# A change to a kernel

A Trainium2 kernel in raw Bass. Each change is traced through the code before it is run; then its result is given, and at the end why.

## The inputs

From the reference program:

~~~python
D_MODEL = 1024
BATCH = 1
SEQ = 256
DEPTH = 2
N_MIXERS = 2
N_POOL_LAYERS = (DEPTH + 1) // 2
N_MOBA_LAYERS = DEPTH // 2
POOL_WINDOWS = (2, 4, 8, 16)
N_POOL_GROUPS = len(POOL_WINDOWS)
POOL_GROUP = D_MODEL // N_POOL_GROUPS
HEAD_DIM = 64
N_HEADS = D_MODEL // HEAD_DIM
MOBA_BLOCK = 256
MOBA_TOPK = 3
Q_CHUNK = 128
NUM_BUCKETS = 32
MAX_DISTANCE = 1024
D_FF = 4 * D_MODEL
EPS = 1e-6
DEPTH_2 = 1
D_CONV = 1024
CONV_K = 31
D_RNN = 1280
LRU_HEADS = 16
LRU_BLOCK = D_RNN // LRU_HEADS
LRU_CONV_K = 4
LRU_C = 8.0
D_FF_2 = ((int(math.ceil(8 * D_MODEL / 3)) + 255) // 256) * 256
IN_SPLITS = (2 * D_CONV, D_RNN, D_RNN, D_MODEL, D_MODEL)
D_IN = sum(IN_SPLITS)
_drawn_inputs = setup_inputs
def setup_inputs(seed=0):
    out = dict(first_inputs(seed))
    for name, value in second_inputs(seed + 1).items():
        if name != "x":
            out[name + "_2"] = value
    return out
def setup_inputs(seed=0):
    import zlib
    import numpy as np
    out = dict(_drawn_inputs(seed))
    spreads = {}
    factors = {'norm_mix': 7.384,
     'norm_mlp': 3.835,
     'pool_scale': 3.608,
     'norm1_g_2': 4.959,
     'b_in_2': 3.388,
     'conv_dw_b_2': 12.495,
     'conv_ln_g_2': 142.965,
     'conv_ln_b_2': 132.477,
     'conv_b_out_2': 92.867,
     'lru_conv_b_2': 12.586,
     'lru_ba_2': 55.546,
     'lru_bx_2': 46.045,
     'norm2_g_2': 17.816,
     'norm_f_g_2': 23.239}
    for name, (base, spread) in spreads.items():
        noise = np.random.default_rng([zlib.crc32(name.encode()), seed]).standard_normal(out[name].shape)
        drawn = base * np.exp(spread * noise) if base else spread * noise
        out[name] = __import__('jax').numpy.asarray(drawn.astype(out[name].dtype))
    for name, factor in factors.items():
        out[name] = (out[name] * factor).astype(out[name].dtype)
    return out
~~~

## The kernel

This version passes the check below. Parts that the changes do not touch are left out, as marked.

~~~python
from contextlib import ExitStack, contextmanager
import math
import numpy as np
import concourse.bass as bass
from concourse import mybir
ALU = mybir.AluOpType
ACT = mybir.ActivationFunctionType
AX = mybir.AxisListType
F32 = mybir.dt.float32
F32R = mybir.dt.float32r
P = 128
SEQ = 256
D = 1024
DC = D // P
FFC = 4 * D // P
RC = 1280 // P
# ... lines 17 to 20 left out
TAPS, RTAPS = 31, 4
UT = 8
PAIR = 2 * UT * P
RAW = 4
HL = 4
LINE, HALF = 128, 16
ROW = 288
HI_LEAD = 4
LO_LEAD = 3
PHASES = [("pool", 2, 8), ("up0", 32, 32), ("down0", 32, 8), ("qkv", 24, 24), ("o", 8, 8),
          ("up1", 32, 32), ("down1", 32, 8), ("glu", 16, 16), ("rx", 10, 10), ("rg", 10, 10),
          ("gates", 8, 20), ("gb", 8, 8), ("ga", 8, 8), ("lru", 10, 8), ("conv", 8, 8),
          ("mix", 8, 8), ("ffn", 44, 44), ("w2", 22, 8)]
GLU_SPLIT = 8
WHOLE = ("rg", "gb", "ga", "lru")
# ... lines 36 to 45 stand in the diff
        units, tiles = units + u, tiles + t
        if name in ACT_READS:
            by_scalar += t
        else:
            by_vector += GLU_SPLIT if name == "glu" else t
    return units
N_UNITS = _phases()
N_PAIRS = N_UNITS // 2
def splits(u):
    return u + 1 - sum(n <= u for n in NATIVE)
def count_of(name, i, j):
    if isinstance(i, int):
        return splits(U0[name] + 8 * i + j)
    return 8 * i + splits(U0[name] + j)
SC1, SH1, G1, SC2, SH2, G2 = range(6)
# ... lines 61 to 65 left out
LRU_TILES, LAST_TILES = second_half(RC), second_half(F2C)
# ... lines 67 to 71 left out
def _columns():
    at = 0
    for name, k in (("c", DC), ("b_mod", 96), ("norm_mix", 16), ("norm_mlp", 16), ("pool_scale", 8),
                    ("norm_final", 8), ("norm1", 8), ("norm2", 8), ("norm_f", 8), ("b_in", 52),
                    ("dw_w", TAPS * DC), ("dw_b", DC), ("ln_g", DC), ("ln_b", DC), ("cb", DC),
                    ("rw", RTAPS * RC), ("rb", RC), ("ba", RC), ("bx", RC), ("lam", RC)):
# ... lines 78 to 81 left out
def gate_tiles():
    return [sorted({r // P for h in range(m * P // 80, (m * P + P - 1) // 80 + 1)
                    for r in range(80 * h, 80 * h + 80)}) for m in range(RC)]
# ... lines 85 to 96 left out
TAPS_AT = {"glu": [0, 0, 0, 0, 1, 1, 1, 1] + 5 * [7] + 3 * [4],
# ... lines 98 to 105 left out
ROWS = 4
# ... lines 107 to 110 left out
ROW_COUNT = [ROWS if g is None else len(kinds) for kinds, g in BATCHES]
MOD_AT = {("up0", 12): HEAD, ("up0", 20): HEAD + 1, ("up0", 28): HEAD + 2}
COLS_AT = {("up0", 14): HEAD, ("up0", 22): HEAD + 1, ("up0", 30): HEAD + 2}
def rows_before(b):
    return sum(ROW_COUNT[:b])
def rows_of(b):
    kinds, g = BATCHES[b]
    return [(kinds, p) for p in range(ROWS)] if g is None else [(8 * kind, g) for kind in kinds]
DOTS = [(base, p) for p in range(4) for base in (8 * G2, 48 + 8 * SC1, 48 + 8 * SH1)] + [(48 + 8 * G2, p) for p in range(4)]
DOTS_AT = {("down0", 8 * p + at): 3 * p + n for p in range(4) for n, at in enumerate((1, 2, 5))}
DOTS_AT.update({("down1", 8 * p): 12 + p for p in range(4)})
# ... lines 122 to 127 left out
def build(nc, weights, w_mod, w_dots, c_row, x_in, vectors, rel_bias, buckets, inv_count, identity, out):
    scratch = nc.dram_tensor("bias_by_distance", [HEADS, 384], F32, kind="Internal").ap()
    with ExitStack() as ctx:
        def sb(name, shape, dt=F32, where=ctx):
            return where.enter_context(nc.sbuf_tensor(name, shape, dt))
        def sem(name):
            return ctx.enter_context(nc.semaphore(name))
        def half_line(name, where=ctx):
            where.enter_context(nc.sbuf_tensor(f"{name}_half_line", [P, HALF], F32, align_bytes=LINE))
        raw = sb("raw", [P, RAW, PAIR])
        w_hi = ctx.enter_context(nc.sbuf_tensor("w_hi", [P, HL, UT * P], F32R, align_bytes=LINE))
        w_lo = sb("w_lo", [P, HL, UT * P], F32R)
        x = sb("x", [P, DC, SEQ])
        half_line("xg_lo")
        xg_lo = sb("xg_lo", [P, DC, ROW], F32R)
        with ExitStack() as part:
            half_line("xg_hi", part)
            xg_hi = sb("xg_hi", [P, DC, ROW], F32R, part)
# ... lines 146 to 159 left out
        acc = sb("acc", [P, SEQ])
        acc2 = sb("acc2", [P, SEQ])
        sq = sb("sq", [P, 2, SEQ])
        ab = sb("ab", [P, 2, SEQ + 2])
        sp = sb("sp", [P, 8, RC])
# ... lines 165 to 206 left out
        with ExitStack() as part:
            RXW = SEQ + RTAPS - 1
            UW = SEQ + TAPS - 1
            rx = sb("rx", [P, RC, RXW], F32, part)
            with ExitStack() as inner:
                half_line("act", inner)
                act_hi = sb("act_hi", [P, RC, SEQ], F32R, inner)
                act_lo = sb("act_lo", [P, RC, SEQ], F32R, inner)
            a2 = sb("a2", [P, RC, SEQ], F32, part)
            sb("behind_a2", [P, RC * SEQ + 2 * HALF], F32, part)
            u = sb("u", [P, DC, UW], F32, part)
            y = sb("y", [P, DC, SEQ], F32, part)
            grg = sb("grg", [P, RC, SEQ], F32, part)
            rt = sb("rt", [P, RC, SEQ], F32, part)
            ig = sb("ig", [P, RC, SEQ], F32, part)
            av = sb("av", [P, RC, SEQ], F32, part)
# ... lines 223 to 230 left out
        four = [ctx.enter_context(nc.psum_tensor(f"bank{b}", [P, 512], F32)) for b in range(4)]
        s_banks = ctx.enter_context(nc.psum_tensor("s_banks", [P, 2, 512], F32))
        banks = four + [s_banks[:, e, :] for e in range(2)] + [ctx.enter_context(nc.psum_tensor(f"bank{b}", [P, 512], F32)) for b in (6, 7)]
        row_banks, col_bank, pool_bank, stat_bank = (banks[4], banks[6]), banks[5], banks[7], banks[6]
        v_bank, t_banks, o_bank = banks[6], (banks[7], banks[6]), banks[3]
# ... lines 236 to 238 left out
        pe_units = sem("pe_units")
        tile_read = sem("tile_read")
# ... lines 241 to 266 left out
        acc_done = sem("acc_done")
        acc2_done = sem("acc2_done")
        xg_hi_done = sem("xg_hi_done")
        xg_lo_done = sem("xg_lo_done")
# ... lines 271 to 293 left out
        act_lo_done = sem("act_lo_done")
# ... lines 295 to 305 left out
        ln_sq, ln_silu, ln_hi, ln_lo = sem("ln_sq"), sem("ln_silu"), sem("ln_hi"), sem("ln_lo")
# ... lines 307 to 311 left out
            return vec[:, VEC[name] + k:VEC[name] + k + n]
        def loop_units(eng, name, step, end=None):
            n = PHASES[[p[0] for p in PHASES].index(name)][1] if end is None else end
            full = n // 8
            if full > 1:
                with eng.Fori(0, full) as i:
                    for j in range(8):
                        step(i, j)
                tail = range(8 * full, n)
            else:
                tail = range(n)
            for v in tail:
                step(v // 8, v % 8)
        def out_bank(name, v):
# ... lines 326 to 334 stand in the diff
                return (banks[4], banks[5], banks[7])[v - 4]
            return banks[(B0[name] + v) % 4]
        def freed(name, v):
            v -= 4
            if v < 0:
                at = [p[0] for p in PHASES].index(name) - 1
                name = PHASES[at][0]
                v += PHASES[at][2]
            if name == "glu" and v >= GLU_SPLIT:
                return u_done, v // 2 + 1
            if name in ACT_READS:
                return act_read, A0[name] + v + 1
            return tile_read, T0[name] + v + 1
        def one(i, k=1):
            return bass.ds(i, k) if not isinstance(i, int) else slice(i, i + k)
# ... lines 350 to 356 left out
        def _(sp):
# ... lines 358 to 369 left out
            def pair(p, s, base=0):
                if not isinstance(p, int):
                    sp.wait_ge(lo_done, 2 * (p - RAW) + 2 - base)
                elif p >= RAW and 2 * (p - RAW) in NATIVE:
                    sp.wait_ge(pe_units, 2 * (p - RAW) + 2)
                elif p >= RAW:
# ... lines 376 to 402 left out
            for p in range(3, U0["qkv"] // 2):
# ... lines 404 to 412 left out
            p0 = U0["qkv"] // 2
            for n in range(12):
                pair_and_pieces(p0 + n)
                if n == 3:
                    sp.wait_ge(pe_units, U0["qkv"])
# ... lines 418 to 423 left out
            loops = (U0["glu"] // 2 - p0) // RAW
            with sp.Fori(0, loops) as i:
# ... lines 426 to 431 left out
            with sp.Fori(0, (N_PAIRS - p0) // RAW) as i:
# ... lines 433 to 439 left out
        def _(pool):
# ... lines 441 to 448 left out
            pool.wait_ge(pe_units, U0["glu"])
# ... lines 450 to 452 left out
        def _(pe):
            def product(dst, slot, s, r_hi, r_lo, start, stop, w=(w_hi, w_lo)):
                by_high(dst, slot, s, r_hi, r_lo, start, w)
                return by_low(dst, slot, s, r_hi, stop, w)
            def by_high(dst, slot, s, r_hi, r_lo, start, w=(w_hi, w_lo)):
                hi = w[0][:, slot, s * P:(s + 1) * P]
                pe.matmul(dst, hi, r_hi, start=start, stop=False, skip_group_check=True)
                pe.matmul(dst, hi, r_lo, start=False, stop=False, skip_group_check=True)
            def by_low(dst, slot, s, r_hi, stop, w=(w_hi, w_lo)):
                lo = w[1][:, slot, s * P:(s + 1) * P]
                return pe.matmul(dst, lo, r_hi, start=False, stop=stop, skip_group_check=True)
            def high_ready(name, i, j):
                pe.wait_ge(hi_done, count_of(name, i, j))
            def low_ready(name, i, j):
                pe.wait_ge(lo_done, count_of(name, i, j))
            def unit_ready(name, i, j):
                high_ready(name, i, j)
                low_ready(name, i, j)
            def row(b, r):
                if r == 0 and b == 1:
                    pe.wait_ge(var_done, 1)
                elif r == 0 and b:
# ... lines 475 to 478 left out
                for k in range(DC):
                    c = k % 4
                    mm = pe.matmul(row_bank[32 * c:32 * c + 32, 0:SEQ], cz[:, k, 31 - r:63 - r],
                                   mod_raw[:, n % SLOTS, SEQ * k:SEQ * (k + 1)], start=r == 0 and k < 4,
                                   stop=r == ROW_COUNT[b] - 1 and k >= 4, tile_position=(0, 32 * c), skip_group_check=True)
                mm.then_inc(mod_rows, 1)
# ... lines 485 to 487 left out
            def cols(b):
# ... lines 489 to 491 left out
                for half in range(2):
                    mm = pe.matmul(col_bank[:, ROWS * half:ROWS * half + ROWS], mod_row[:, b % 2, half * P:(half + 1) * P],
                                   pick[:], start=True, stop=True)
                mm.then_inc(mod_cols, 1)
# ... lines 496 to 500 left out
            def stats(ready, src, at=0, dst=stat_bank):
                pe.wait_ge(*ready)
                pe.matmul(dst[:, at:at + SEQ], ones[:], src[:], start=True, stop=True).then_inc(stat_mm, 1)
            pe.wait_ge(consts, 8)
            pe.wait_ge(c_act, 1)
            def pool_group(g):
                unit_ready("pool", 0, g // 2)
                pe.wait_ge(pool_in, g + 1)
                if g:
                    pe.wait_ge(tile_read, 2 * g)
                for m in (2 * g, 2 * g + 1):
                    for kk in range(2):
                        mm = product(pool_bank[:, SEQ * (m % 2):SEQ * (m % 2 + 1)], g // 2, 2 * (m % 4) + kk, pool_hi[:, 2 * g + kk, :],
                                     pool_lo[:, 2 * g + kk, :], kk == 0, kk == 1, (pool_w_hi, pool_w_lo))
                mm.then_inc(pool_mm, 1)
            def early(g, units=range(4)):
                pe.wait_ge(shift_done, g + 1)
                for j in units:
                    unit_ready("up0", 0, j)
                    for k in (2 * g, 2 * g + 1):
                        pe.wait_ge(xg_lo_done, k + 1)
                        mm = product(out_bank("up0", j)[:, 0:SEQ + 2], (U0["up0"] + j) % HL, k, xg_hi[:, k, 0:SEQ + 2],
                                     xg_lo[:, k, 0:SEQ + 2], k == 0, k == DC - 1)
                    if j == 0 and g in (0, 2):
                        mm.then_inc(pe_units, 1)
                    if g == 3:
                        mm.then_inc(pe_units, 1)
                        if j == 1:
                            stats((acc_done, 8), acc)
            row(0, 0)
            stats((stat_in, 1), acc)
# ... lines 532 to 534 left out
            pe.matmul(banks[0][0:HEADS, 0:384], rbx[:], bkt[:], start=True, stop=True).then_inc(bias_mm, 1)
# ... lines 536 to 554 left out
            pe.wait_ge(bias_cp, 1)
            early(0, (0, 1))
            row(5, 1)
            cols(5)
            pool_group(3)
            row(6, 0)
            early(1, (0, 1))
            row(6, 1)
            cols(6)
            early(0, (2, 3))
            row(7, 0)
            early(1, (2, 3))
            row(7, 1)
            early(2, (0,))
# ... lines 569 to 576 stand in the diff
                    pe.wait_ge(*((mod_read, HEAD), (tile_read, T0["up0"]), (mod_copied, HEAD))[j - 4])
                elif name in ("rx", "conv", "mix") or name == "glu" and 8 * i + j >= 4:
# ... lines 579 to 588 stand in the diff
                    mm = by_low(dst[:, 0:n], (U0[name] + j) % HL, k, r_hi[:, k, 0:n], k == DC - 1)
                mm.then_inc(pe_units, 1)
            def down(name, i, j):
                high_ready(name, i, j)
# ... lines 593 to 599 stand in the diff
                        pe.wait_ge(hid_lo_done, base + k + 1)
                    by_high(dst[:, 0:SEQ], (U0[name] + j) % HL, s, hid_hi[:, k, :], hid_lo[:, k, :], k == 0)
                low_ready(name, i, j)
                for s in range(UT):
                    k = 8 * (j % 4) + s
                    mm = by_low(dst[:, 0:SEQ], (U0[name] + j) % HL, s, hid_hi[:, k, :], k == FFC - 1)
                mm.then_inc(pe_units, 1)
# ... lines 607 to 631 stand in the diff
                            step(i, j)
            up_phase("up0")
            first_down("down0")
            def scores(a):
                pe.wait_ge(qkv_done, 3 * a + 2)
                if a:
                    pe.wait_ge(logit_done, a)
                else:
                    pe.wait_ge(mod_read, len(BATCHES))
                heads = [slice(64 * e, 64 * e + 64) for e in range(2)]
                for e, r in enumerate(heads):
                    pe.matmul(s_banks[:, e, 0:128], qT[r, a % 2, 0:128], kT[r, a % 2, 0:128], start=True, stop=True)
                for e, r in enumerate(heads):
                    mm = pe.matmul(s_banks[:, e, 128:384], qT[r, a % 2, 128:256], kT[r, a % 2, :], start=True, stop=True)
                mm.then_inc(score_done, 1)
# ... lines 647 to 654 left out
            def turn(a):
# ... lines 656 to 658 left out
                for e in range(2):
                    if e == 1:
                        pe.wait_ge(vt_copied, a + 1)
                    for b in range(3):
                        mm = pe.transpose(t_banks[e][:, b * P:(b + 1) * P], probn[:, e, b * P:(b + 1) * P], ident[:])
                    mm.then_inc(pt_done, 1)
            def weigh(a):
                pe.wait_ge(pt_copied, 2 * a + 2)
                if a:
                    pe.wait_ge(o_lo_done, a)
                for e in range(2):
                    dst = o_bank[64 * e:64 * e + 64, :]
                    pe.matmul(dst[:, 0:256], vtok[:, a % 2, 64 * e:64 * e + 64], pT[:, e, 0:256], start=True, stop=False,
                              skip_group_check=True)
                    mm = pe.matmul(dst[:, 128:256], vtok[:, a % 2, 128 + 64 * e:192 + 64 * e], pT[:, e, 256:384],
                                   start=False, stop=True, skip_group_check=True)
                mm.then_inc(pv_done, 1)
            def o_part(j, chunks):
                unit_ready("o", 0, j)
                pe.wait_ge(tile_read, T0["o"] + max(0, j - 3))
                for k in chunks:
                    pe.wait_ge(o_lo_done, k + 1)
# ... lines 681 to 692 stand in the diff
                if a >= 0:
                    scores(a)
                if a >= 1:
                    weigh(a - 1)
                qkv_unit(3 * j + 1)
                if a >= 0:
                    values(a)
                qkv_unit(3 * j + 2)
                if a >= 0:
                    turn(a)
            scores(DC - 1)
            weigh(DC - 2)
            o_part(0, range(0, 6))
            values(DC - 1)
            o_part(1, range(0, 6))
            o_part(2, range(0, 6))
            turn(DC - 1)
            for j in range(3):
                o_part(j, (6,))
            weigh(DC - 1)
            for j in range(8):
                o_part(j, (7,) if j < 3 else range(DC))
            up_phase("up1")
            first_down("down1")
            def native(name, v, src):
                at = U0[name] + v
                slot = (at // 2) % RAW
                pe.wait_ge(landed[slot], 16 * (at // 8 + 1))
                pe.wait_ge(*freed(name, v))
                for k in range(DC):
# ... lines 723 to 739 stand in the diff
                native("rg", v, h32)
            g = 0
            for n, (m, which, k, start, stop) in enumerate(GATES):
                w, s = GATE_AT[n]
                if s == 0:
                    unit_ready("gates", 0, w)
                if start:
                    pe.wait_ge(act_lo_done, max(gate_tiles()[m]) + 1)
                    pe.wait_ge(*freed("gates", g))
                mm = product(out_bank("gates", g)[:, 0:SEQ], (U0["gates"] + w) % HL, s, act_hi[:, k, :], act_lo[:, k, :],
                             start, stop)
                g += stop
                if n == len(GATES) - 1 or GATE_AT[n + 1][1] == 0:
                    mm.then_inc(pe_units, 1)
# ... lines 754 to 757 left out
            def lru(v):
                at, q = U0["lru"] + v, v % 5
                slot = (at // 2) % RAW
                pe.wait_ge(landed[slot], 16 * (at // 8 + 1))
                if v < 5:
                    pe.wait_ge(hb_done, q + 1)
                for s in range(UT):
                    m, k = (s % 4, 2 * q + s // 4) if v < 5 else LRU_TILES[UT * q + s]
                    if k == 0 and (m < 4 or m == 7):
                        pe.wait_ge(*freed("lru", m))
                    mm = pe.matmul(out_bank("lru", m)[:, 0:SEQ], raw[:, slot, ((at % 2) * UT + s) * P:((at % 2) * UT + s + 1) * P],
                                   rt[:, k, :], start=k == 0, stop=k == RC - 1, skip_group_check=True)
                mm.then_inc(pe_units, 1)
            def halves(name, v, per, r_hi, r_lo, ready):
                h, r = v // per, v % per
                high_ready(name, v // 8, v % 8)
                for s in range(UT):
                    k, m = 2 * r + s // 4, 4 * h + s % 4
# ... lines 776 to 782 stand in the diff
                    k, m = 2 * r + s // 4, 4 * h + s % 4
                    mm = by_low(out_bank(name, m)[:, 0:SEQ], (U0[name] + v) % HL, s, r_hi[:, k, :], k == 2 * per - 1)
                mm.then_inc(pe_units, 1)
            for v in range(10):
                lru(v)
                if v == 0:
# ... lines 789 to 802 stand in the diff
            for j in range(4):
                whole("ffn", 5, j, xg_hi, xg_lo, SEQ)
            for v in range(11):
                halves("w2", v, 11, f_hi, f_lo, (f_lo_done, 0))
            for v in range(11, 22):
                high_ready("w2", 0, v)
                for s in range(UT):
                    m, k = LAST_TILES[UT * (v - 11) + s]
                    by_high(banks[m][:, 0:SEQ], (U0["w2"] + v) % HL, s, f_hi[:, k, :], f_lo[:, k, :], k == 0)
                low_ready("w2", 0, v)
                for s in range(UT):
                    m, k = LAST_TILES[UT * (v - 11) + s]
                    mm = by_low(banks[m][:, 0:SEQ], (U0["w2"] + v) % HL, s, f_hi[:, k, :], k == F2C - 1)
                mm.then_inc(pe_units, 1)
            stats((acc_done, 53), acc, dst=banks[0])
        @block.scalar
        def _(act):
            def split(name, i, j):
                at = U0[name] + j + HI_LEAD
                if isinstance(i, int) and (8 * i + at >= N_UNITS or 8 * i + at in NATIVE):
                    return
                slot = (at // 2) % RAW
                act.wait_ge(landed[slot], 16 * i + 16 * (at // 8 + 1))
                if not isinstance(i, int) or 8 * i + at >= U0["up0"] + HL:
                    act.wait_ge(pe_units, 8 * i + at - HL + 1)
                act.activation(pool_w_hi[:, at, :] if name == "pool" and at < 2 else w_hi[:, at % HL, :], raw[:, slot, (at % 2) * UT * P:(at % 2 + 1) * UT * P],
# ... lines 829 to 835 left out
            def mod_work(name, v):
                if (name, v) in MOD_AT:
                    mod_copy(MOD_AT[name, v])
                if (name, v) == ("up0", 16):
# ... lines 840 to 850 left out
            act.activation(sp[:, 0, :], col("lam", 0, RC), ACT.Abs).then_inc(c_act, 1)
# ... lines 852 to 860 left out
            def high_square(g, b):
                act.wait_ge(gain_done, b + 1)
                for m in (2 * g, 2 * g + 1):
                    act.wait_ge(tile_read, m + 1)
                    act.activation(xg_hi[:, m, 0:SEQ], x[:, m, :], ACT.Copy, scale=gain[:, 1, m:m + 1]).then_inc(xg_hi_done, 1)
                for m in (2 * g, 2 * g + 1):
                    if m >= 2:
                        act.wait_ge(acc_done, m - 1)
# ... lines 869 to 892 left out
            def res_square(name, n, i, j, gains, m_end=None):
                m = 2 * i + j
                act.wait_ge(tile_read, 2 * i + (T0[name] + j + 1))
                if name == "down0":
                    act.wait_ge(gain_done, HEAD + 1 + m // 2)
                if gains is not None:
                    act.activation(chunk(xg_hi, m), chunk(x, m), ACT.Copy, scale=gains(m)).then_inc(xg_hi_done, 1)
                if name == "down1":
# ... lines 901 to 904 left out
            def col_at(name, m):
                return vec[:, bass.ds(m + VEC[name], 1)] if not isinstance(m, int) else col(name, m)
            def gain_at(n):
                return lambda m: gain[:, n, one(m)]
            def up(name, i, j):
                act.wait_ge(tile_read, 8 * i + (T0[name] + j + 1))
                base = 0 if name == "up0" else 32
# ... lines 912 to 914 left out
                if isinstance(i, int):
                    mod_work(name, 8 * i + j)
                if name == "up1" or 8 * i + j >= 7:
                    split(name, i, j)
                elif 8 * i + j in (0, 2, 4):
                    split(name, 0, 4 + j // 2)
            def up_phase(name, n):
                unrolled = 32 if name == "up0" else 16
                for v in range(unrolled):
                    if v == 0:
                        root(n)
                        if name == "up0":
# ... lines 927 to 929 left out
                if name == "up1":
                    act.preload_act_table(ACT.Relu)
                    with act.Fori(2, 4) as i:
                        for j in range(8):
                            up(name, i, j)
            def down(name, i, j, n, gains):
                if j % 4 == 3:
                    res_square(name, n, i, j // 4, gains)
                if name == "down0":
                    mod_work(name, 8 * i + j)
                split(name, i, j)
            up_phase("up0", 2)
            for v in range(32):
                down("down0", v // 8, v % 8, 1, gain_at(2))
# ... lines 944 to 957 left out
            def projected(j, part):
                v = 3 * j + part
                act.wait_ge(tile_read, T0["qkv"] + v + 1)
# ... lines 961 to 968 left out
                split("qkv", v // 8, v % 8)
# ... lines 970 to 992 left out
            up_phase("up1", 4)
            loop_units(act, "down1", lambda i, j: down("down1", i, j, 3, lambda m: gain1[:, one(m)]))
            def activate(name, n, k, dst, func, b):
                act.wait_ge(tile_read, T0[name] + n + 1)
                act.activation(dst, ab[:, n % 2, 0:SEQ], func, bias=col("b_in", b)).then_inc(z_done, 1)
            def activate_psum(name, n, dst, func, b):
                act.wait_ge(pe_units, U0[name] + n + 1)
                act.activation(dst, out_bank(name, n)[:, 0:SEQ], func, bias=col("b_in", b)).then_inc(act_read, 1)
            def xb_high(m):
                act.wait_ge(xb_done, m + 1)
                act.activation(act_hi[:, m, :], rx[:, m, RTAPS - 1:], ACT.Copy).then_inc(act_hi_done, 1)
# ... lines 1004 to 1011 left out
            for v in range(16):
# ... lines 1013 to 1019 left out
                if v % 2 == 1:
                    if m >= 2:
                        act.wait_ge(u_done, m - 1)
                    if v < GLU_SPLIT:
                        act.wait_ge(tile_read, T0["glu"] + v + 1)
                        src = ab[:, 1, 0:SEQ]
                    else:
                        act.wait_ge(pe_units, U0["glu"] + v + 1)
                        src = out_bank("glu", v)[:, 0:SEQ]
                    act.activation(sq[:, m % 2, :], src, ACT.Sigmoid, bias=col("b_in", v)).then_inc(z_done, 1)
                elif m >= 1:
                    first_tap(m - 1)
                split("glu", v // 8, v % 8)
            for v in range(10):
# ... lines 1034 to 1036 left out
                for m in range(RC):
# ... lines 1038 to 1042 left out
            act.wait_ge(pe_units, U0["rg"])
            act.activation(h32b[:, :, 0:SEQ], h32[:], ACT.Copy).then_inc(h32_moved, 1)
            for v in range(10, 20):
                for m in range(RC):
# ... lines 1047 to 1053 left out
            for v in range(GATE_UNITS):
                while g < 20 and GATE_DONE[g] == v:
                    m, which = g // 2, g % 2
                    act.wait_ge(pe_units, U0["gates"] + v + 1)
                    act.activation((rt, ig)[which][:, m, :], out_bank("gates", g)[:, 0:SEQ], ACT.Sigmoid,
# ... lines 1059 to 1061 left out
            act.wait_ge(act_read, A0["gates"] + 20)
            for m in range(RC):
                act.activation(av[:, m, :], rt[:, m, :], ACT.Exp, scale=sp[:, 6, m:m + 1]).then_inc(decay_done, 1)
            act.wait_ge(decay_done, RC)
            act.wait_ge(pe_units, U0["gb"])
            act.activation(a2[:], av[:], ACT.Square)
            for m in range(RC):
# ... lines 1069 to 1077 left out
            def ln_activate(m):
                act.activation(y[:, m, :], y[:, m, :], ACT.Silu, bias=col("ln_b", m), scale=col("ln_g", m)).then_inc(ln_silu, 1)
                act.wait_ge(ln_silu, m + 1)
                act.activation(xg_hi[:, m, 0:SEQ], y[:, m, :], ACT.Copy).then_inc(ln_hi, 1)
# ... lines 1082 to 1094 left out
            for m in range(8):
                split("conv", 0, m)
                act.wait_ge(m_done, m + 1)
                act.activation(act_hi[:, m, :], sga[:, m, :], ACT.Copy).then_inc(act_hi_done, 1)
            for m in range(8):
                res_square("mix", 4, 0, m, lambda m: col("norm2", m))
                split("mix", 0, m)
            def ffn(i, j):
                if j % 2 == 0:
                    act.wait_ge(tile_read, 8 * i + (T0["ffn"] + j + 1))
                    act.activation(sq[:, (j // 2) % 2, :], ab[:, 0, 0:SEQ], ACT.Silu).then_inc(f_silu, 1)
                split("ffn", i, j)
            for j in range(8):
                if j == 0:
                    root(8)
                ffn(0, j)
            act.preload_act_table(ACT.Silu)
            with act.Fori(1, 5) as i:
                for j in range(8):
                    ffn(i, j)
            for j in range(4):
                ffn(5, j)
            for v in range(22):
                for m in W2_DONE.get(v, ()):
                    res_square("w2", 5, 0, m, None)
                split("w2", v // 8, v % 8)
            root(9)
        @block.vector
        def _(ve):
# ... lines 1124 to 1128 left out
            def split(name, i, j):
                at = U0[name] + j + LO_LEAD
                if isinstance(i, int) and (8 * i + at >= N_UNITS or 8 * i + at in NATIVE):
                    return
                slot = (at // 2) % RAW
                ve.wait_ge(hi_done, count_of(name, i, j + LO_LEAD))
                hi, lo = (pool_w_hi[:, at, :], pool_w_lo[:, at, :]) if name == "pool" and at < 2 else (w_hi[:, at % HL, :], w_lo[:, at % HL, :])
                ve.tensor_tensor(lo, raw[:, slot, (at % 2) * UT * P:(at % 2 + 1) * UT * P], hi.bitcast(F32), ALU.subtract).then_inc(lo_done, 1)
            def rsqrt(n, dst, first=True):
# ... lines 1138 to 1141 left out
                link(ve.tensor_tensor(dst, newt[:, 1, :], newt[:, 0, :], ALU.mult))
# ... lines 1143 to 1145 left out
            def norm(n, nv, dst, src=stat_bank):
                variance(n, nv, src)
                rsqrt(nv, dst)
# ... lines 1149 to 1204 left out
            ve.tensor_reduce(acc[:], over_chunks(h_pad[:, :, 16:]), AX.X, ALU.add).then_inc(stat_in, 1)
# ... lines 1206 to 1219 left out
            def pool_means(g):
# ... lines 1221 to 1223 left out
                sums = [s2[:, c, :], s4[:, 2 * g - 2:2 * g, :], s8[:, 2 * g - 4:2 * g - 2, :], s16[:, 0:2, :]][:g + 1]
# ... lines 1225 to 1235 left out
            def pool_residual(g):
                ve.wait_ge(pool_mm, g + 1)
                for m in (2 * g, 2 * g + 1):
                    ve.scalar_tensor_tensor(x[:, m, :], pool_bank[:, SEQ * (m % 2):SEQ * (m % 2 + 1)], gate0[:, m:m + 1], x[:, m, :],
                                            ALU.mult, ALU.add).then_inc(tile_read, 1)
            def operand(g, b):
# ... lines 1242 to 1247 left out
                for m in (2 * g, 2 * g + 1):
                    ve.wait_ge(xg_hi_done, m + 1)
                    ve.scalar_tensor_tensor(xg_lo[:, m, 0:SEQ], x[:, m, :], gain[:, 1, m:m + 1], xg_hi[:, m, 0:SEQ].bitcast(F32),
                                            ALU.mult, ALU.subtract).then_inc(xg_lo_done, 1)
                for m in (2 * g, 2 * g + 1):
                    ve.wait_ge(sq_done, m + 1)
                    if m:
                        ve.wait_ge(acc_done, m)
                        ve.tensor_tensor(acc[:], acc[:], sq[:, m % 2, :], ALU.add).then_inc(acc_done, 1)
                    else:
                        ve.tensor_copy(acc[:], sq[:, 0, :]).then_inc(acc_done, 1)
# ... lines 1259 to 1264 left out
            ve.tensor_copy(bydist[:], banks[0][0:HEADS, 0:384]).then_inc(bias_cp, 1)
# ... lines 1266 to 1290 left out
            def evict(name, i, j):
                ve.wait_ge(pe_units, 8 * i + (U0[name] + j + 1))
                src = out_bank(name, 8 * i + j if name == "up0" else j)
                ve.tensor_tensor(ab[:, j % 2, :], src[:, 0:SEQ + 2], rstd[:], ALU.mult).then_inc(tile_read, 1)
# ... lines 1295 to 1325 left out
            def up_phase(name, n):
# ... lines 1327 to 1332 left out
                unrolled = 32 if name == "up0" else 16
# ... lines 1334 to 1339 left out
            def clear(n, two=False):
                ve.memset(acc[:], 0.0).then_inc(acc_done, 1)
                if two:
                    ve.memset(acc2[:], 0.0).then_inc(acc2_done, 1)
            def residual(name, i, j, gate):
                m = 2 * i + j
                dst, src = chunk(x, m), out_bank(name, j)[:, 0:SEQ]
                if gate is None:
                    ve.tensor_tensor(dst, src, dst, ALU.add).then_inc(tile_read, 1)
                else:
                    g = modv[:, gate + m:gate + m + 1] if isinstance(m, int) else modv[:, bass.ds(m + gate, 1)]
                    ve.scalar_tensor_tensor(dst, src, g, dst, ALU.mult, ALU.add).then_inc(tile_read, 1)
            def finish(name, n, i, j, gains):
                m = 2 * i + j
                if gains is not None:
                    ve.wait_ge(xg_hi_done, 2 * i + (8 * n + j + 1))
                    src = xg_hi[:, one(m), 0:SEQ].rearrange("p a n -> p (a n)")
                    dst = xg_lo[:, one(m), 0:SEQ].rearrange("p a n -> p (a n)")
                    ve.scalar_tensor_tensor(dst, chunk(x, m), gains(m), src.bitcast(F32), ALU.mult, ALU.subtract)\
                        .then_inc(xg_lo_done, 1)
                ve.wait_ge(sq_done, 2 * i + (8 * n + j + 1))
                ve.wait_ge(acc_done, 2 * i + (9 * n + j))
                if name == "down1":
                    ve.wait_ge(acc2_done, 2 * i + (j + 1))
                    ve.tensor_tensor(acc2[:], acc2[:], sq[:, 1, :], ALU.add).then_inc(acc2_done, 1)
                ve.tensor_tensor(acc[:], acc[:], sq[:, 0 if name == "down1" else j % 2, :], ALU.add).then_inc(acc_done, 1)
            def down(name, n, i, j, gate, gains):
                mod_work(name, 8 * i + j)
                if name == "down1" and 8 * i + j == 2:
                    softplus()
                if j % 4 < 3:
                    split(name, i, j)
                else:
                    ve.wait_ge(pe_units, 8 * i + (U0[name] + j + 1))
                    residual(name, i, j // 4, gate)
                    split(name, i, j)
                    finish(name, n, i, j // 4, gains)
# ... lines 1377 to 1406 left out
            def projected(j, part):
                v = 3 * j + part
                ve.wait_ge(pe_units, U0["qkv"] + v + 1)
                if v >= 2:
                    ve.wait_ge(qkv_done, v - 1)
                ve.tensor_tensor(ab[:, v % 2, :], out_bank("qkv", v)[:, 0:SEQ + 2], rstd[:], ALU.mult).then_inc(tile_read, 1)
# ... lines 1413 to 1435 left out
            for j in range(8):
                ve.wait_ge(pe_units, U0["o"] + j + 1)
# ... lines 1438 to 1446 left out
            def scaled(name, v, w=SEQ):
                ve.wait_ge(pe_units, U0[name] + v + 1)
                ve.tensor_tensor(ab[:, v % 2, 0:SEQ], out_bank(name, v)[:, 0:SEQ], rstd[:, 0:SEQ], ALU.mult).then_inc(tile_read, 1)
# ... lines 1450 to 1456 left out
            def low(n, m, src, ready):
                ve.wait_ge(*ready)
                ve.wait_ge(act_hi_done, n + 1)
                ve.tensor_tensor(act_lo[:, m, :], src, act_hi[:, m, :].bitcast(F32), ALU.subtract).then_inc(act_lo_done, 1)
# ... lines 1461 to 1476 left out
            for v in range(16):
# ... lines 1478 to 1485 left out
                if v == 8:
                    ve.tensor_copy(var[:], acc2[:]).then_inc(var_done, 1)
# ... lines 1488 to 1505 left out
                more_taps(TAPS_AT["glu"][v])
# ... lines 1507 to 1527 left out
            for v in range(16):
                if v == 0:
                    ve.wait_ge(act_read, A0["gates"] + 20)
                    link(ve.tensor_tensor(ig[:], ig[:], rx[:, :, RTAPS - 1:], ALU.mult))
                if v == MULT_AT:
                    ve.wait_ge(decay_done, 2 * RC)
# ... lines 1534 to 1541 left out
            def layernorm_steps(v):
                if v == 0:
                    ve.wait_ge(tap_done, LAST_TAPS)
                    ve.tensor_reduce(acc2[:], over_chunks(y[:]), AX.X, ALU.add).then_inc(stat_in, 1)
# ... lines 1546 to 1553 left out
                if v == 2:
                    ve.wait_ge(ln_sq, 1)
                    ve.tensor_reduce(acc2[:], over_chunks(u[:, :, 0:SEQ]), AX.X, ALU.add).then_inc(stat_in, 1)
# ... lines 1557 to 1560 left out
            for v in range(10):
# ... lines 1562 to 1565 left out
                for m in {5: (0, 1, 2, 3), 7: (4,), 8: (5,), 9: (6, 7)}.get(v, ()):
                    ve.wait_ge(pe_units, U0["lru"] + (5 if m < 4 else LRU_UNIT[m] + 1))
                    if m == 0:
                        ve.wait_ge(act_read, A0["ga"] + 8)
                    ve.tensor_tensor(sgb[:, m, :], out_bank("lru", m)[:, 0:SEQ], sgb[:, m, :], ALU.mult).then_inc(tile_read, 1)
                layernorm_steps(v)
                if 5 < v:
                    for m in (2 * v - 12, 2 * v - 11):
                        ve.wait_ge(ln_hi, m + 1)
                        ve.tensor_tensor(xg_lo[:, m, 0:SEQ], y[:, m, :], xg_hi[:, m, 0:SEQ].bitcast(F32), ALU.subtract).then_inc(ln_lo, 1)
            for m in range(8):
                ve.wait_ge(pe_units, U0["conv"] + m + 1)
                ve.scalar_tensor_tensor(sga[:, m, :], out_bank("conv", m)[:, 0:SEQ], col("cb", m), sga[:, m, :], ALU.add,
                                        ALU.mult).then_inc(tile_read, 1)
# ... lines 1580 to 1582 left out
                ve.wait_ge(tile_read, T0["conv"] + m + 1)
# ... lines 1584 to 1586 left out
            for m in range(8):
                ve.wait_ge(pe_units, U0["mix"] + m + 1)
# ... lines 1589 to 1593 left out
            def ffn(i, j):
                t = 8 * i + (T0["ffn"] + j + 1)
                ve.wait_ge(pe_units, 8 * i + (U0["ffn"] + j + 1))
                ve.tensor_tensor(ab[:, j % 2, 0:SEQ], out_bank("ffn", j)[:, 0:SEQ], rstd[:, 0:SEQ], ALU.mult).then_inc(tile_read, 1)
                split("ffn", i, j)
                if j % 2 == 1:
                    m, b = 4 * i + j // 2, (j // 2) % 2
                    ve.wait_ge(tile_read, t)
# ... lines 1602 to 1616 left out
            for v in range(22):
                split("w2", v // 8, v % 8)
                for m in W2_DONE.get(v, ()):
                    ve.wait_ge(pe_units, U0["w2"] + (11 if m < 4 else LAST_UNIT[m] + 1))
# ... lines 1621 to 1644 left out
def stream(inputs):
    units = []
# ... lines 1647 to 1742 left out
~~~

## The check

Each version is built for the chip and then run in the instruction-level simulator with its race detector on. The run must end, and the outputs must be finite and agree with the reference within bounds. A version can fail by a data race, a semaphore race, a deadlock, NaN or inf, wrong values, a read of memory that it has not written, or a refusal by the build. The simulator fills memory that was never written with NaN and refuses most reads of bytes that still belong to an earlier tile.

## Change 1, to the kernel above

~~~diff
--- before.py
+++ after.py
@@ -36,10 +36,11 @@
 ACT_READS = ("rg", "gates", "gb", "ga")
 U0, B0, T0, A0, NATIVE = {}, {}, {}, {}, set()
 def _phases():
-    units = tiles = by_vector = by_scalar = 0
+    units = tiles = by_vector = by_scalar = turned = 0
     for name, u, t in PHASES:
-        U0[name], B0[name], T0[name], A0[name] = units, tiles, by_vector, by_scalar
+        U0[name], B0[name], T0[name], A0[name] = units, tiles + turned, by_vector, by_scalar
         if name == "glu":
+            B0[name], turned = tiles + 2, 2
             NATIVE.update(range(units + GLU_SPLIT, units + u))
         if name in WHOLE:
             NATIVE.update(range(units, units + u))
@@ -326,9 +327,9 @@
             if name in ("down0", "down1"):
                 return banks[v % 2]
             if name == "qkv":
-                return banks[v % 3]
+                return banks[(v + 2) % 3]
             if name == "w2":
-                return banks[v]
+                return banks[(v + 2) % 4 if v < 4 else v]
             if name == "up0" and v in (4, 5, 6):
                 return (banks[5], banks[7], banks[4])[v - 4]
             if name == "lru" and 4 <= v < 7:
@@ -569,8 +570,7 @@
             cols(7)
             early(2, (1, 2, 3))
             early(3)
-            def whole(name, i, j, r_hi, r_lo, n, ready=None):
-                high_ready(name, i, j)
+            def bank_free(name, i, j):
                 if name == "qkv":
                     pe.wait_ge(tile_read, T0[name] + 8 * i + j - 2)
                 elif name == "up0" and i == 0 and j in (4, 5, 6):
@@ -579,10 +579,29 @@
                     pe.wait_ge(*freed(name, 8 * i + j))
                 else:
                     pe.wait_ge(tile_read, 8 * i + (T0[name] + j - 3))
+            def first_two(name, r_hi, r_lo, n, ready):
+                early_chunks = DC - 2
+                for part in (range(0, early_chunks), range(early_chunks, DC)):
+                    for j in range(2):
+                        dst, slot = out_bank(name, j), (U0[name] + j) % HL
+                        if part[0] == 0:
+                            high_ready(name, 0, j)
+                            bank_free(name, 0, j)
+                        for k in part:
+                            if j == 0:
+                                pe.wait_ge(ready[0], ready[1] + k + 1)
+                            by_high(dst[:, 0:n], slot, k, r_hi[:, k, 0:n], r_lo[:, k, 0:n], k == 0)
+                        if part[0] == 0:
+                            low_ready(name, 0, j)
+                        for k in part:
+                            mm = by_low(dst[:, 0:n], slot, k, r_hi[:, k, 0:n], k == DC - 1)
+                        if part[-1] == DC - 1:
+                            mm.then_inc(pe_units, 1)
+            def whole(name, i, j, r_hi, r_lo, n):
+                high_ready(name, i, j)
+                bank_free(name, i, j)
                 dst = out_bank(name, 8 * i + j if name in ("up0", "qkv") else j)
                 for k in range(DC):
-                    if j == 0 and ready is not None:
-                        pe.wait_ge(ready[0], ready[1] + k + 1)
                     by_high(dst[:, 0:n], (U0[name] + j) % HL, k, r_hi[:, k, 0:n], r_lo[:, k, 0:n], k == 0)
                 low_ready(name, i, j)
                 for k in range(DC):
@@ -593,7 +612,7 @@
                 base = 0 if name == "down0" else 32
                 dst = out_bank(name, j // 4)
                 if j % 4 == 0:
-                    pe.wait_ge(tile_read, 2 * i + (T0[name] + j // 4 - 1))
+                    pe.wait_ge(tile_read, 2 * i + (T0[name] + j // 4 - (1 if not isinstance(i, int) or i or j else 3)))
                 for s in range(UT):
                     k = 8 * (j % 4) + s
                     if j < 4:
@@ -607,25 +626,27 @@
                 if name == "down0":
                     mod_work(name, 8 * i + j)
             def first_down(name):
-                pe.wait_ge(tile_read, T0[name])
-                if name == "down0":
-                    for v in range(32):
-                        down(name, v // 8, v % 8)
-                else:
-                    loop_units(pe, name, lambda i, j: down(name, i, j))
+                for v in range(32 if name == "down0" else 8):
+                    down(name, v // 8, v % 8)
+                if name == "down1":
+                    with pe.Fori(1, 4) as i:
+                        for j in range(8):
+                            down(name, i, j)
             def up_phase(name):
-                pe.wait_ge(tile_read, T0[name])
+                if name == "up0":
+                    pe.wait_ge(tile_read, T0[name])
                 sums = (acc_done, 8 if name == "up0" else 26)
                 pe.wait_ge(shift_done, 4 if name == "up0" else 6)
                 def step(i, j):
-                    whole(name, i, j, xg_hi, xg_lo, SEQ + 2, (xg_lo_done, 0 if name == "up0" else 16))
+                    whole(name, i, j, xg_hi, xg_lo, SEQ + 2)
                     if isinstance(i, int):
                         mod_work(name, 8 * i + j)
                 unrolled = 32 if name == "up0" else 16
-                for v in range(4 if name == "up0" else 0, unrolled):
+                if name == "up1":
+                    first_two(name, xg_hi, xg_lo, SEQ + 2, (xg_lo_done, 16))
+                    stats(sums, acc)
+                for v in range(4 if name == "up0" else 2, unrolled):
                     step(v // 8, v % 8)
-                    if v == 0:
-                        stats(sums, acc)
                 if name == "up1":
                     with pe.Fori(2, 4) as i:
                         for j in range(8):
@@ -681,12 +702,13 @@
                     mm = product(out_bank("o", j)[:, 0:SEQ], (U0["o"] + j) % HL, k, o_hi[:, k, :], o_lo[:, k, :], k == 0, k == DC - 1)
                     if k == DC - 1:
                         mm.then_inc(pe_units, 1)
-            pe.wait_ge(tile_read, T0["qkv"])
             pe.wait_ge(shift_done, 5)
             def qkv_unit(v):
-                whole("qkv", v // 8, v % 8, xg_hi, xg_lo, SEQ + 2, (xg_lo_done, 8))
                 if v == 0:
+                    first_two("qkv", xg_hi, xg_lo, SEQ + 2, (xg_lo_done, 8))
                     stats((acc_done, 17), acc)
+                elif v > 1:
+                    whole("qkv", v // 8, v % 8, xg_hi, xg_lo, SEQ + 2)
             for j in range(DC):
                 a = j - 1
                 qkv_unit(3 * j)
@@ -723,17 +745,16 @@
                     mm = pe.matmul(out_bank(name, v)[:, 0:SEQ], raw[:, slot, ((at % 2) * UT + k) * P:((at % 2) * UT + k + 1) * P],
                                    src[:, k, 0:SEQ], start=k == 0, stop=k == DC - 1)
                 mm.then_inc(pe_units, 1)
-            pe.wait_ge(tile_read, T0["glu"])
-            for v in range(16):
+            first_two("glu", xg_hi, xg_lo, SEQ, (xg_lo_done, 24))
+            stats((acc_done, 35), acc)
+            stats((acc2_done, 9), acc2, SEQ)
+            for v in range(2, 16):
                 if v < GLU_SPLIT:
-                    whole("glu", v // 8, v % 8, xg_hi, xg_lo, SEQ, (xg_lo_done, 24) if v == 0 else None)
+                    whole("glu", v // 8, v % 8, xg_hi, xg_lo, SEQ)
                 else:
                     if v == GLU_SPLIT:
                         pe.wait_ge(h32_done, DC)
                     native("glu", v, h32)
-                if v == 0:
-                    stats((acc_done, 35), acc)
-                    stats((acc2_done, 9), acc2, SEQ)
             for v in range(10):
                 whole("rx", v // 8, v % 8, xg_hi, xg_lo, SEQ)
             for v in range(10):
@@ -776,7 +797,7 @@
                     if h == 0 and s % 4 == 0:
                         pe.wait_ge(ready[0], ready[1] + k + 1)
                     if r == 0 and s < 4:
-                        pe.wait_ge(*((tile_read, T0[name]) if name == "w2" else freed(name, m)))
+                        pe.wait_ge(*((tile_read, T0[name] + m - 3) if name == "w2" else freed(name, m)))
                     by_high(out_bank(name, m)[:, 0:SEQ], (U0[name] + v) % HL, s, r_hi[:, k, :], r_lo[:, k, :], k == 0)
                 low_ready(name, v // 8, v % 8)
                 for s in range(UT):
@@ -789,14 +810,16 @@
                     stats((stat_in, 2), acc2)
                 if v == 3:
                     stats((stat_in, 3), acc2)
-            for j in range(8):
-                whole("conv", 0, j, xg_hi, xg_lo, SEQ, (ln_lo, 0))
-            for j in range(8):
-                whole("mix", 0, j, act_hi, act_lo, SEQ, (act_lo_done, RC))
-            for j in range(8):
-                whole("ffn", 0, j, xg_hi, xg_lo, SEQ, (xg_lo_done, 32))
-                if j == 0:
-                    stats((acc_done, 44), acc)
+            first_two("conv", xg_hi, xg_lo, SEQ, (ln_lo, 0))
+            for j in range(2, 8):
+                whole("conv", 0, j, xg_hi, xg_lo, SEQ)
+            first_two("mix", act_hi, act_lo, SEQ, (act_lo_done, RC))
+            for j in range(2, 8):
+                whole("mix", 0, j, act_hi, act_lo, SEQ)
+            first_two("ffn", xg_hi, xg_lo, SEQ, (xg_lo_done, 32))
+            stats((acc_done, 44), acc)
+            for j in range(2, 8):
+                whole("ffn", 0, j, xg_hi, xg_lo, SEQ)
             with pe.Fori(1, 5) as i:
                 for j in range(8):
                     whole("ffn", i, j, xg_hi, xg_lo, SEQ)
~~~

### Trace

1. Hunks in order.
   - `_phases`: `B0` becomes 122 for glu (was 120), and +2 for every later phase. `U0`, `T0` and `A0` are unchanged.
   - `out_bank`: qkv uses `(v + 2) % 3`; w2 tiles 0..3 use `(v + 2) % 4`.
   - `whole` is split into `bank_free` and `whole`. The new `first_two` interleaves units 0 and 1, chunks 0..5 then 6..7.
   - `down`: the first wait on `tile_read` is T0-3.
   - `first_down` drops its T0 wait. down1 is 8 unrolled units plus `Fori(1, 4)`.
   - `up_phase`: only up0 keeps its T0 wait; up1 uses `first_two`, then `stats`.
   - qkv and glu: the T0 wait is gone and `first_two` comes before `stats`.
   - `halves`: w2 waits `T0 + m - 3`.
   - conv, mix, ffn: `first_two`, then the rest.

2. Tables by hand.
   - U0: up0 2, down0 34, qkv 66, o 90, up1 98, down1 130, glu 162, rx 178, lru 222, conv 232, mix 240, ffn 248, w2 292.
   - T0: up0 8, down0 40, qkv 48, o 72, up1 80, down1 112, glu 120, rx 128, lru 138, conv 146, mix 154, ffn 162, w2 206.
   - New B0: glu 122, rx 138, rg 148, gates 158, gb 178, ga 186, lru 194, conv 202, mix 210, ffn 218, w2 262.

3. down0 and down1, first tile. Does unit 0 write bank 0 before its last reader ends? Up tile 28 sits in bank 0 (8+28 and 80+28 are both 0 mod 4), and its read makes `tile_read` 37 and 109. The wait is 40-3=37 and 112-3=109: exact. Unit 4 (bank 1) waits T0+1-1=T0, more than tile 29 needs. For register `i` the value is `2*i + T0 + j//4 - 1`: i=1, j=0 gives T0+1, which is tile 0 read, also bank 0. At i=3, j=4 it gives T0+6, tile 5 in bank 1. Exact.

4. Does the smaller loop change counts? For down1, `count_of` gives `8*i + splits(130+j)` and no native unit lies below 170, so i=1 continues from 138. Slots `(130+j)%4` repeat every 8 units. Trips 1, 2, 3 plus the unrolled eight make 32 units. The printed wait on `hid_lo_done` with `base+k+1` still stands before each first read of a hidden chunk.

5. qkv banks. v=0 goes to bank 2, v=1 to bank 0, v=2 to bank 1, v=3 to bank 2. Down0 used banks 0 and 1; bank 2 was last up0 tile 30, read by count 39. Waits `T0 + v - 2`: v=0 needs 46, above 39. v=1 needs 47, which is down0 tile 6 of bank 0 (40+7). v=2 needs 48, tile 7 of bank 1. v=3 needs 49, tile 0. Exact. v=23 is bank 1, and `o_part` waits T0["o"]=72, so all qkv tiles are read before banks 0..2 are reused. Bank 3 stays `o_bank`. The Vector read uses the same `out_bank("qkv", v)`.

6. up1 after o. Tile 0 in bank 0 waits 77, o tile 4 in bank 0 (72+5). Tile 1 waits 78, o tile 5. Closed.

7. glu. v=0 bank 2, v=1 bank 3, waits 117 and 118; both banks last held up1 tiles 30 and 31, read by 112. v=2 bank 0 waits 119, down1 tile 6 (112+7, bank 0). v=3 bank 1 waits 120, tile 7. This is why the turn by 2 is there. v>=4 goes through `freed`, four tiles back, same bank.

8. Phases after the turn. From rx onward each B0 differs from its neighbour by the tile count, as before, so four-back still means the same bank. The special places are lru and w2. lru m=0..3 use banks 2,3,0,1; ga tile 4+m is in (190+m)%4, the same. lru 7 is (201)%4=1 and waits lru tile 3, (197)%4=1. conv 0..2 use banks 2,3,0, last held by lru 0..2, and wait for lru 4..6, which Vector reads later. conv 3 uses bank 1, waits lru 7 in bank 1. mix 0 (bank 2) waits conv 4 (206%4=2). ffn 0 (bank 2) waits 159, mix 4 (214%4=2).

9. w2. m=0 goes to bank 2 and waits 203: ffn tile 40, bank 258%4=2. m=1 waits 204, tile 41, bank 3. m=2 waits 205, tile 42, bank 0. m=3 waits 206, tile 43, bank 1. Tiles from 4 up still have `banks[v]`, agreeing with `banks[m]` in the second loop if `LAST_TILES` holds m of 4..7; its body is left out, but `LAST_UNIT[m]` is used only for m not below 4. The last `stats` into `banks[0]` waits `acc_done` 53, past every residual, so m=2 living there is harmless. The Vector line that reads w2 is left out; the printed `residual` takes `out_bank(name, j)`.

10. Flags in `first_two`. Per tile: high 0..5, low 0..5, high 6..7, low 6..7. `start` is true only on the k=0 first matmul, `stop` only on the last low. The Trainium skill's PSUM page says `first_mm` clears written bits over the bank and the quadrants written, so interleaving these two tiles, each on all 128 partitions with its own `start`, is safe only in separate banks. Pairs are (2,0), (0,1), (2,3), (2,3), (2,3), (2,3): separate. Each of 8 chunks gets three products once.

11. Operand readiness. j=0 waits `ready[1]+k+1` for each k in its part; j=1 follows on the same in-order matmul stream, with the same k already waited for. xg_lo comes after a wait on `xg_hi_done`, so xg_hi is covered. For conv it is `ln_lo`, for mix `act_lo_done` from RC=10. `pe_units` rises for j=0, then j=1, both at the end.

12. Deadlock: unit 0's increment now needs unit 1's weights. Scalar splits unit v+4, waiting for `pe_units` of at-3, so unit 1 of a phase needs only the previous phase's unit n-3. Vector splits v+3, so units 0..2 are subtracted during the previous phase's last three steps, before the norm that waits on `stat_mm`. For down0 v=30 makes qkv 1. Units 0 and 1 share a raw pair, as every U0 here is even. Chunks 6 and 7 come from `finish`, which waits only on `sq_done`, `acc_done` and `xg_hi_done`. No cycle.
   The vector split inside the lru loop falls in left-out lines; the conv phase's needs are of the same form.

13. Orderings once carried by the dropped T0 waits. `stats` into bank 6 for qkv waits `acc_done` 17, incremented after down0 tile 7's residual, so it implies `tile_read` 48; likewise 26, 35, 44. Pool's `pe_units` wait for U0["glu"] still means all down units complete. `pe_units` of a `first_two` phase implies all eight low chunks, hence all earlier residuals. down unit 0 no longer implies up tiles 29..31 are read, but unit 4 waits for them, and hidden chunks have their own waits.

14. up1 units 0 and 1 skip `mod_work`. Printed `MOD_AT` and `COLS_AT` name only up0, and `scores(0)` waits for `mod_read` of all batches before up1, so no row is owed there.

15. Weighing. No fault was met. The riskiest new access is glu tile 2 writing bank 0 right after down1: closed by `tile_read` T0-1=119, down1 tile 6. Equally tight is w2 tile 0 in bank 2, closed by `T0[name] + m - 3`. The remaining doubt is a left-out line naming a bank directly. The forecast is a pass.

Verdict before the run: it passes the check (chance of passing: 88 in 100).

### Result

The version passed the check. It also gave the right result on a Trainium2 chip.

## Why change 1 passed

A near version failed with a data race:

~~~text
PsumBankConflict: PSUM bank conflict (core 0): PE WRITE(bank0) and the earlier DVE READ(bank0) both use PSUM bank 0, partitions 0-31, and nothing orders them: the earlier instruction is DVE instruction #1385 and engine PE is only synchronized with DVE instructions through #1379.
Prior Instruction I-12466 : DVE TensorTensor wait:S[pe_units]>=291 out=[dt.float32@ab_set:[[516, 128], [1, 256]]] in=[dt.float32@bank0_set:[[512, 128], [1, 256]], dt.float32@rstd_set:[[258, 128], [1, 256]]] op=AluOpType.mult  update:S[tile_read]++1
[cut]
~~~

From that version to this one:

~~~diff
--- before.py
+++ after.py
@@ -330,5 +330,5 @@
                 return banks[(v + 2) % 3]
             if name == "w2":
-                return banks[v]
+                return banks[(v + 2) % 4 if v < 4 else v]
             if name == "up0" and v in (4, 5, 6):
                 return (banks[5], banks[7], banks[4])[v - 4]
~~~

The easiest place to break is the handover from ffn to w2. The change lowers the w2 wait from `T0[name]` (206, every ffn tile read) to `T0[name] + m - 3`, so tile m starts after only ffn tile 40 + m has been read. That is safe only if no ffn tile after 40 + m lies in the bank that w2 tile m writes.

With `B0["ffn"]` = 218, ffn tiles 40..43 lie in banks 2, 3, 0, 1. `return banks[(v + 2) % 4 if v < 4 else v]` puts w2 tiles 0..3 in those same banks.

The near version kept `return banks[v]`, so w2 tile 0 went to bank 0 after `tile_read` 203. The message's Vector read waits for `pe_units` 291 = 248 + 43, which is ffn tile 42, in bank 0 (260 % 4). Its read makes `tile_read` 205, two more than the wait asks. The message does not name the PE instruction's tile, but with `banks[v]` only w2 tile 0 lies in bank 0.

In the kernel before the change, `banks[v]` was protected by the full wait on 206.

The deciding rule is in the message: a write and an earlier read of one bank with nothing ordering them. The Trainium skill's PSUM page agrees that two engines must be kept apart by bank and quadrant. The other shortened waits also cover the bank's last reader, for example glu tile 2 in bank 0 at 119.

The trace in hindsight. The forecast was right. Step 9 decided it: it paired w2 waits 203 to 206 with ffn tiles 40 to 43 in banks 2, 3, 0, 1. Steps 7 and 8 did the same for glu and the later phases.

Step 12 is false in "Chunks 6 and 7 come from `finish`, which waits only on `sq_done`, `acc_done` and `xg_hi_done`". For down1, `finish` also has `ve.wait_ge(acc2_done, 2 * i + (j + 1))`; conv's and mix's chunks are counted by `ln_lo` and `act_lo_done`, not by `finish`.

The pass settles, for the simulator, the doubts of steps 9, 12 and 15 that rested on left-out lines: the body of `LAST_TILES`, the Vector split in lru, and a bank named directly.

To carry over. When a wait for a whole phase is loosened to a count per tile, compute for each new tile the bank it writes and the tile that last used that bank, and check that the count covers that tile's read, above all where the next phase picks its banks by its own formula.
